# A change to a kernel

A Trainium2 kernel in raw Bass. Each change is traced through the code before it is run; then its result is given, and at the end why.

## The inputs

From the reference program:

~~~python
D_MODEL = 1024
BATCH = 1
SEQ = 1024
DEPTH = 1
DEC_BATCH = 8
DEC_SEQ = 1
PAST_LEN = 8192
PAGE_SIZE = 128
CONV_WIDTH = 3
CONV_A_WIDTH = D_MODEL // 2
SSM_WIDTH = D_MODEL // 2
SSM_GROUP = 16
SSM_GROUPS = SSM_WIDTH // SSM_GROUP
SSM_STATE = 64
D_FF = 2816
PLE_DIM = 256
NORM_EPS = 1e-6
DT_MIN = 1e-3
DT_MAX = 1e-1
IN_PROJ_WIDTH = 3 * CONV_A_WIDTH + SSM_WIDTH + 2 * D_MODEL
SPLITS = (CONV_A_WIDTH, 2 * CONV_A_WIDTH, 3 * CONV_A_WIDTH,
          3 * CONV_A_WIDTH + SSM_WIDTH, 3 * CONV_A_WIDTH + SSM_WIDTH + D_MODEL)
kernel_name = "hybrid_shortconv_s5_convffn_step"
~~~

## The kernel

This version passes the check below. Parts that the changes do not touch are left out, as marked.

~~~python
import math
from contextlib import ExitStack
import concourse.bass as bass
from concourse import mybir
F32 = mybir.dt.float32
F32R = mybir.dt.float32r
I32 = mybir.dt.int32
ALU = mybir.AluOpType
ACT = mybir.ActivationFunctionType
P = 128
D = 1024
SEQ = 1024
NB = 8
T = SEQ + NB
NCH = 3
TN = T // NCH
DT = D // P
CA = D // 2
CT = CA // P
FF = 2816
FT = FF // P
FP = FT // 2
PLE = 256
# ... lines 24 to 30 stand in the diff
NS = 64
CH = 8
NC = SEQ // CH
NBLK = NC // CH
UC = NC + NB
UW = NC + 2 * NB
SW = 2 * NB + NC
EPS = 1e-6
# ... lines 39 to 47 left out
K_MIX, K_FFN, K_PLE, K_CAW, K_CAB, K_DSK, K_FW, K_FB = 0, 8, 16, 24, 36, 40, 44, 110
# ... lines 49 to 56 left out
N_END, G_END = N_P6 + 12 * (FP - 1), G_P6 + 4 * (FP - 1)
N_DOWN_END = N_END + 3
N_P7, G_P7 = N_DOWN_END + DT, G_END + 3
N_PW0, N_G1 = N_P7 + 1, N_P7 + 2
N_P7L, G_P7L = N_P7 + 4, G_P7 + 2
N_P8 = N_P7L + 12
# ... lines 63 to 73 left out
M_PT = M_YO(CT)
M_OUT = M_PT + 5
# ... lines 76 to 85 left out
        self.eng, self.sem, self.n, self.i, self.per = eng, sem, 0, None, 0
    def link(self, ins):
        ins.then_inc(self.sem, 1)
        self.n += 1
        self.eng.wait_ge(self.sem, self.n if self.i is None else self.i * self.per + self.n)
# ... lines 91 to 96 left out
def decoder_step(nc, a, out):
    ctx = ExitStack()
    with ctx:
        def sem(name):
            return ctx.enter_context(nc.semaphore(name))
        base = (nc.sbuf_base + 31) // 32 * 32
        TB4 = 4 * T
        A0 = base
        B0 = A0 + 16 * TB4
        C0 = B0 + 8 * TB4
        D0 = C0 + 8 * TB4
        E0 = D0 + 8 * TB4
        def at(name, shape, off, dt=F32):
            return nc.alloc_sbuf_tensor_at(name, shape, dt, offset=off)
        XH = at("XH", [P, DT * T], A0, F32R)
        XL = at("XL", [P, DT * T], A0 + 8 * TB4, F32R)
        XLo = A0 + 8 * TB4
        VA1 = at("VEC1", [NK1, P], XLo + 4 * (7 * T + UCOL[2]))
        VA2 = at("VEC2", [NK2, P], XLo + 4 * (7 * T + UCOL[2]) + 512)
# ... lines 116 to 123 stand in the diff
        BB = at("BB", [P, 2, NJ, HG], B0 + 16384 + 9216)
        VA = at("VA", [P, 2 * CT * T], B0, F32R)
        TL = at("TL", [P, DT * T], B0, F32R)
        GH = at("GH", [P, 2 * T], B0, F32R)
        GL = at("GL", [P, 2 * T], B0 + 2 * TB4, F32R)
        PH = at("PH", [P, PT * T], B0 + 4 * TB4, F32R)
        PL = at("PL", [P, PT * T], B0 + 6 * TB4, F32R)
        SST = at("SST", [NB + 1, 2 * NJ * P], B0)
        AP = at("AP", [NJ, NPOW, P], C0)
        tiny0 = C0 + NPOW * 512
# ... lines 134 to 144 left out
        W1 = at("W1", [P, 2, NJ, P], C0)
        TO = at("TO", [P, G, P], C0 + 16384)
        WC = at("WC", [P, G, P], C0)
        TF = at("TF", [P, DT * T], C0)
        TH = at("TH", [P, DT * T], C0, F32R)
        DHW = at("DHW", [P, 2 * D], C0, F32R)
        DLW = at("DLW", [P, 2 * D], C0 + 8192, F32R)
        DST = at("DST", [P, 2, D], C0 + 16384)
        PST = at("PST", [P, DT, PLE], C0 + 24576)
        PHW = at("PHW", [P, 2 * D], C0 + 24576, F32R)
        PLW = at("PLW", [P, 2 * D], C0 + 16384, F32R)
        OST = at("OST", [NB + 2, CA + FF], C0)
        XT = at("XT", [P, DT * T], D0)
# ... lines 158 to 162 left out
        BBP = at("BBP", [P, 2, NJ, 2 * HG], B0 + 8192)
        APT = at("APT", [P, NPOW, NJ], D0 + 27776)
        YGH = at("YGH", [P, CT * T], D0, F32R)
        YGL = at("YGL", [P, CT * T], D0 + CT * TB4, F32R)
        VA_HI = (4, 6, 0, 2)
        RS = at("RS", [P, T], E0)
        W0 = E0 + TB4
        WST = at("WST", [P, 2, D], W0)
        WH = at("WH", [P, 2 * D], W0 + 8192, F32R)
        WL = at("WL", [P, 2 * D], W0 + 16384, F32R)
        T0 = W0 + 24576
        TA = at("TA", [P, T], T0)
        TBf = at("TB", [P, T], T0 + TB4)
        TC = at("TC", [P, T], T0 + 2 * TB4)
        SQ = (TC, TA, TBf)
        XS = at("XS", [NB, D], T0)
        BN = at("BN", [P, 2, NJ, HG], T0 + 2 * TB4)
        CTT = at("CTT", [P, 2, NJ, HG], tiny0 + 9280)
        ST1 = at("ST1", [P, 512], B0 + 3 * TB4)
        ST2 = at("ST2", [P, 512], B0 + 3 * TB4 + 2048)
        k0 = T0 + 3 * TB4
        IDN = at("IDN", [P, P], k0)
        ONES = at("ONES", [P, P], k0 + 512)
        KV = at("KV", [P, NK1 + NK2], k0 + 1024)
        CB = at("CB", [P, CT + FT, 2 * NB], k0 + 1024 + 544)
        LAST = at("LAST", [P, CT + FT, NB + 2], k0 + 1568 + 1664)
        FS = at("FS", [P, 2, NJ, NB + 1], k0 + 3232 + 1056)
        S0 = at("S0", [P, 2, NJ, NB], k0 + 4288 + 1152)
        PSS = at("PSS", [NB, PLE], k0 + 5440)
        US = at("US", [P, CT, NB], k0 + 5440 + 1024)
# ... lines 193 to 199 stand in the diff
        uscr = nc.dram_tensor("uscr", [CA, T], F32, kind="Internal").ap()
        yscr = nc.dram_tensor("yscr", [G, P, UC], F32, kind="Internal").ap()
        w2scr = nc.dram_tensor("w2scr", [P, 2, NJ, P], F32, kind="Internal").ap()
        sscr = nc.dram_tensor("sscr", [CT, P, 4, 2, UC], F32, kind="Internal").ap()
        s_idn = sem("s_idn")
        s_lam = sem("s_lam")
        s_vec = sem("s_vec")
# ... lines 207 to 212 left out
        s_mf = sem("s_mf")
        s_stage = [sem("s_stage0"), sem("s_stage1")]
        s_wh = sem("s_wh")
        s_wl = sem("s_wl")
        s_po = sem("s_po")
        s_ev = sem("s_ev")
# ... lines 219 to 272 left out
        s_gl = sem("s_gl")
        s_pc = sem("s_pc")
        s_dst = sem("s_dst")
        s_dh = sem("s_dh")
        s_dl = sem("s_dl")
        s_p = sem("s_p")
        s_ph = sem("s_ph")
# ... lines 280 to 287 stand in the diff
        block = ctx.enter_context(nc.Block())
        def set3(n):
            s = n % 2
            return PS[:, 3 * s:3 * s + 3, 0:TN]
# ... lines 292 to 299 stand in the diff
            return t[:, bass.ts(m, T)]
        def power_rows(eng, link, o, v, js, n, tmp, sign, between=()):
            nj = len(js)
            js = slice(js[0], js[-1] + 1)
            w = [APT[:, 0:2 * n, js].rearrange("p (k c) j -> p c j k", c=2)[:, c].unsqueeze(3).to_broadcast([P, nj, n, HG])
                 for c in range(2)]
            x = [v[:, c, js].unsqueeze(2).to_broadcast([P, nj, n, HG]) for c in range(2)]
            m4 = tmp[:, 0:nj * n * HG].rearrange("p (j k h) -> p j k h", j=nj, k=n)
            o4 = [o[:, c, js].rearrange("p j (k h) -> p j k h", k=n) for c in range(2)]
            add, sub = (ALU.add, ALU.subtract) if sign > 0 else (ALU.subtract, ALU.add)
# ... lines 310 to 318 left out
            return eng.tensor_tensor(o4[1], o4[1], m4, add)
        @block.sync
        def _(sp):
# ... lines 322 to 327 left out
            wgt = a["w_ple_gate"][0].rearrange("(k p) n -> p k n", p=P)
            wdn = a["w_down"][0].rearrange("(f p) n -> p f n", p=P)
            wpl = a["w_ple"][0].rearrange("(f p) n -> p f n", p=P)
            def load(slot, src, tiles=DT, off=0):
                dst = WST[:, slot, off * P:(off + tiles) * P].rearrange("p (k n) -> p k n", n=P)
                sp.dma_start(dst, src).then_inc(s_stage[slot], 16)
            def tiles_of(w, col):
                return w[:, :, bass.ts(col, P)]
# ... lines 336 to 356 left out
            for q in (2, 3):
                sp.wait_ge(s_wl, q - 1)
# ... lines 359 to 366 left out
            sp.dma_start(xscr.rearrange("m p t -> p m t"), XT[:, :].rearrange("p (m t) -> p m t", t=T)).then_inc(s_xsp, 16)
            def conv_group(g):
                q, part = divmod(g - G_P2, 3)
                sp.wait_ge(s_wl, g - 1)
# ... lines 371 to 405 left out
            sp.wait_ge(s_mf, M_G + 4)
# ... lines 407 to 421 left out
            def gate_load(m, i, j):
                sp.wait_ge(s_wl, i * 4 + (G_P3 + 2 * j - 1))
                load(0, tiles_of(win, m + IN_GA))
            def out_load(m, i, j):
                sp.wait_ge(s_wl, i * 4 + (G_P3 + 2 * j))
# ... lines 427 to 438 left out
            def y_loads(i):
# ... lines 440 to 445 left out
                for g in range(8):
                    sp.dma_start(TA[g * HG:(g + 1) * HG, 0:SEQ].rearrange("h (i c) -> h i c", c=NC),
                                 yscr[i * 8 + g].rearrange("(i h) c -> h i c", h=HG)[:, :, 0:NC]).then_inc(s_yl, 16)
                    sp.dma_start(TA[g * HG:(g + 1) * HG, SEQ:T], yscr[i * 8 + g, 0:HG, NC:UC]).then_inc(s_yl, 16)
                sp.dma_start(TBf[:, :], uscr[bass.ts(i, P), :]).then_inc(s_yl, 16)
# ... lines 451 to 456 left out
            with sp.Fori(0, DT) as m:
                sp.wait_ge(s_wl, m * 2 + (G_P4 - 1))
                load(0, tiles_of(win, m + IN_GS))
                sp.wait_ge(s_wl, m * 2 + G_P4)
                load(1, tiles_of(wgb, m), CT)
                load(1, tiles_of(wga, m), CT, CT)
            with sp.Fori(0, 4) as i:
                for j in range(2):
                    sp.wait_ge(s_wl, i * 2 + (G_P5 + j - 1))
                    load(j, tiles_of(wo, i * 2 + j))
                for j in range(2):
# ... lines 468 to 470 left out
                    sp.dma_start((TA, TBf)[j][:, :], xscr[i * 2 + j]).then_inc(s_xr[j], 16)
            sp.wait_ge(s_wl, G_A0 - 1)
            load(0, tiles_of(wup, 0))
            sp.wait_ge(s_wl, G_P6 - 1)
            load(G_P6 % 2, tiles_of(wup, FT))
            sp.wait_ge(s_po, N_P5 + DT)
# ... lines 477 to 479 left out
            with sp.Fori(0, FP - 1) as p:
                for j, col in ((1, p * 2 + 1), (2, p * 2 + (FT + 1)), (3, p * 2 + 2), (4, p * 2 + (FT + 2))):
                    sp.wait_ge(s_wl, p * 4 + (G_P6 + j - 1))
                    load((G_P6 + j) % 2, tiles_of(wup, col))
                    if j == 3:
                        sp.wait_ge(s_dl, p + 1)
                        sp.dma_start(DST[:, :, :], wdn[:, bass.ds(p * 2 + 2, 2), :]).then_inc(s_dst, 16)
            for j, col in ((1, FT - 1), (2, 2 * FT - 1)):
                sp.wait_ge(s_wl, G_END + j - 1)
                load((G_END + j) % 2, tiles_of(wup, col))
            for m in range(2):
                sp.wait_ge(s_wl, G_P7 + m - 1)
                load((G_P7 + m) % 2, tiles_of(wgt, m))
# ... lines 493 to 498 stand in the diff
                    load(j, tiles_of(wgt, i * 2 + (2 + j)))
            sp.wait_ge(s_mf, M_OUT + 15)
            sp.dma_start(out["conv_a_p"][0, 0], OST[0:2, 0:CA]).then_inc(s_so, 16)
            sp.dma_start(out["conv_a_s"][0, :, 1, :], OST[2:2 + NB, 0:CA]).then_inc(s_so, 16)
            sp.dma_start(out["conv_a_s"][0, :, 0, :], a["state_conv_a"][0, :, 1, :]).then_inc(s_so, 16)
            sp.dma_start(out["ffn_p"][0, 0], OST[0:2, CA:]).then_inc(s_so, 16)
            sp.dma_start(out["ffn_s"][0, :, 1, :], OST[2:2 + NB, CA:]).then_inc(s_so, 16)
            sp.dma_start(out["ffn_s"][0, :, 0, :], a["state_ffn_conv"][0, :, 1, :]).then_inc(s_so, 16)
            for c, part in enumerate(("re", "im")):
# ... lines 508 to 517 stand in the diff
                    sp.dma_start(out["y_sample"][:, 0, :], OUTT[t % NOUT][0:NB, :]).then_inc(s_or[t % NOUT], 16)
            for r in range(NOUT):
                sp.wait_ge(s_or[r], 16 * len(range(r, DT + 1, NOUT)))
            sp.wait_ge(s_so, 160)
        @block.gpsimd
        def _(pool):
            nc.gpsimd.memset(IDN[:, :], 0.0).then_inc(s_idn, 1)
            nc.gpsimd.memset(ONES[:, :], 1.0).then_inc(s_idn, 1)
            nc.gpsimd.memset(EP[:, :], EPS).then_inc(s_idn, 1)
            nc.gpsimd.memset(SSQ[:, :, :], 1.0).then_inc(s_idn, 1)
            pool.wait_ge(s_idn, 4)
            nc.gpsimd.affine_select(out=IDN[:, :], in_=IDN[:, :], compare_op=ALU.not_equal, fill=1.0, base=0,
                                    pattern=[[-1, P]], channel_multiplier=1).then_inc(s_idn, 1)
            def lo(g, slot, tiles=DT):
                pool.wait_ge(s_wh, g + 1)
                w = slice(slot * D, slot * D + tiles * P)
                nc.gpsimd.tensor_tensor(WL[:, w], WST[:, slot, 0:tiles * P], WH[:, w].bitcast(F32),
                                        ALU.subtract).then_inc(s_wl, 1)
            def add_squares(m, sq):
                pool.wait_ge(s_sq, m + 1)
                pool.wait_ge(s_acc, m + 1)
                nc.gpsimd.tensor_tensor(RS[:, :], RS[:, :], sq[:, :], ALU.add).then_inc(s_acc, 1)
# ... lines 540 to 544 left out
            for g in range(4):
                lo(g, g % 2)
            pool.wait_ge(s_xl1, NCH * DT)
            pool.wait_ge(s_xsp, 16)
            clear_u(0)
            lo(4, 0)
            lo(5, 1)
            lo(6, 0)
            pool.wait_ge(s_mf, M_AP[1] + 1)
# ... lines 554 to 560 left out
            with pool.Fori(0, DT) as m:
                lo(m * 2 + (G_P3 + 1), 1, CT)
                lo(m * 2 + (G_P3 + 2), 0)
            with pool.Fori(0, DT) as m:
                lo(m * 2 + (G_P4 + 1), 1)
                lo(m * 2 + (G_P4 + 2), 0)
            pool.wait_ge(s_ev, N_P4 + 3 * (DT - 1) + 1)
            nc.gpsimd.memset(RS[:, :], 0.0).then_inc(s_acc, 1)
            with pool.Fori(0, 4) as i:
                for j in range(2):
                    lo(i * 2 + (G_P5 + j + 1), (j + 1) % 2)
                    add_squares(i * 2 + j, TC)
# ... lines 573 to 576 left out
            lo(G_P6, G_P6 % 2)
            lo(G_P6 + 1, 0)
            with pool.Fori(0, FP - 1) as p:
                lo(p * 4 + (G_P6 + 2), 1)
                lo_down(p)
                for j in (2, 3, 4):
                    lo(p * 4 + (G_P6 + 1 + j), (G_P6 + 1 + j) % 2)
            lo(G_END + 2, 1)
            lo_down(FP - 1)
            lo(G_P7, 0)
            pool.wait_ge(s_dh, FP + 1)
            nc.gpsimd.tensor_tensor(PLW[:, :], DST[:, :, :].rearrange("p f n -> p (f n)"),
                                    PHW[:, :].bitcast(F32), ALU.subtract).then_inc(s_dl, 1)
            lo(G_P7 + 1, 1)
            for m in range(1, DT):
                pool.wait_ge(s_sq, DT + m)
# ... lines 593 to 600 stand in the diff
            copy = lambda o, i, f=ACT.Copy, **k: nc.scalar.activation(o, i, f, **k)
            def hi(g, slot, n_first, tiles=DT, i=None, per_trip=0):
                act.wait_ge(s_stage[slot], _stage_count(g, i, per_trip))
                if n_first is not None:
                    act.wait_ge(s_po, n_first)
                copy(WH[:, slot * D:slot * D + tiles * P], WST[:, slot, 0:tiles * P]).then_inc(s_wh, 1)
            def evict_misc(k, o, i, **kw):
                act.wait_ge(s_md, k + 1)
                copy(o, i, **kw).then_inc(s_mf, 1)
            def split_hi(count, xt, m, gain, sq, sums):
                if not isinstance(sums, int):
                    act.wait_ge(s_acc, sums)
                copy(tile(XH, m), xt, scale=gain).then_inc(s_xh, 1)
                if isinstance(sums, int):
                    act.wait_ge(s_acc, sums)
                copy(sq[:, :], xt, ACT.Square).then_inc(s_sq, 1)
            def rms(count, n):
                act.wait_ge(s_nm, count)
                copy(v3(RS[:, :]), set3(n + 1), ACT.Sqrt, bias=EP[:, :], scale=1.0 / D).then_inc(s_rt, 1)
# ... lines 620 to 624 left out
            X3 = XT[:, :].rearrange("p (m t) -> p m t", t=T)
            def x_evict(t):
                w = P if t < DT else NB
                act.wait_ge(s_xt, 2 * t + 1)
                copy(X3[:, 0:4, t * P:t * P + w], bank(0)[:, :].rearrange("p (m t) -> p m t", t=P)[:, :, 0:w]).then_inc(s_xe[0], 1)
            def split_x(c):
                for r in range(2):
                    act.wait_ge(s_xe[r], 3 * (c + 1))
                for m in range(DT):
                    copy(tile(XH, m)[:, UCOL[c]:UCOL[c + 1]], tile(XT, m)[:, UCOL[c]:UCOL[c + 1]],
                         scale=KV[:, K_MIX + m:K_MIX + m + 1]).then_inc(s_xh1, 1)
            def squares(first, end):
                for t in range(first, end):
                    act.wait_ge(s_xt, 2 * t + 2)
                    rows, ssq = (XN[:, t, :], SSQ[:, 0, t:t + 1]) if t < DT else (XS[:, :], SSQ[0:NB, 0, t:t + 1])
                    copy(rows, rows, ACT.Square, accum_out=ssq).then_inc(s_xq, 1)
            def roots(c):
                act.wait_ge(s_xq, 3 * c + 3)
                copy(SSQ[:, 1, 3 * c:3 * c + 3], SSQ[:, 0, 3 * c:3 * c + 3], ACT.Sqrt,
                     bias=EP[:, :], scale=1.0 / D).then_inc(s_xs, 1)
# ... lines 645 to 658 left out
            act.wait_ge(s_mf, M_VEC + 1)
# ... lines 660 to 669 left out
            for c in range(2):
# ... lines 671 to 675 left out
                last.then_inc(s_mf, 1)
# ... lines 677 to 685 left out
            copy(CS[:, :, :], KF[:, :, :], ACT.Sin).then_inc(s_sin, 1)
# ... lines 687 to 694 left out
            def raw_h(q):
                act.wait_ge(s_po, N_P2 + 3 * q + 1)
# ... lines 697 to 700 left out
                copy(v3(TBf[:, :]), set3(N_P2 + 3 * q)).then_inc(s_ev, 1)
            def tap(q):
# ... lines 703 to 707 left out
                copy(TA[:, :], TBf[:, :], ACT.Identity, scale=KV[:, K_CAW + 2 * CT + q:K_CAW + 2 * CT + q + 1],
                     bias=KV[:, K_CAB + q:K_CAB + q + 1]).then_inc(s_cb, 1)
# ... lines 710 to 713 left out
            act.wait_ge(s_xl1, NCH * DT)
# ... lines 715 to 730 left out
            def evict_y(q):
                for s in range(4):
# ... lines 733 to 740 left out
                    act.wait_ge(s_mf, k + 1)
                    act.dma_start(yscr[8 * q + 2 * s:8 * q + 2 * s + 2].rearrange("g p c -> p g c"), yt[:, :, :]).then_inc(landed, 16)
            def va_hi(q):
# ... lines 744 to 748 left out
                copy(tile(VA, VA_HI[q]), TA[:, :]).then_inc(s_vh, 1)
# ... lines 750 to 775 left out
            def tiles_p3(i):
                for j in range(2):
# ... lines 778 to 784 left out
                    copy(tile(TF, m), tile(TF, m), ACT.Sigmoid).then_inc(s_sa, 1)
# ... lines 786 to 794 left out
                copy(TC[:, SEQ:T], TA[:, SEQ:T], ACT.Gelu_apprx_tanh).then_inc(s_yg, 1)
# ... lines 796 to 798 left out
                copy(tile(YGH, i), TC[:, :]).then_inc(s_yg, 1)
# ... lines 800 to 803 left out
            with act.Fori(0, 4) as i:
                for j in range(2):
# ... lines 806 to 809 left out
                    copy(TA[:, :], TA[:, :], ACT.Sigmoid).then_inc(s_sg, 1)
                    act.wait_ge(s_po, i * 6 + (n + 2))
                    act.wait_ge(s_tf, i * 2 + (j + 1))
                    copy(v3(TBf[:, :]), set3(n + 1), ACT.Sigmoid).then_inc(s_ev, 1)
                    act.wait_ge(s_tf, i * 2 + (j + 2))
                    copy(tile(TH, i * 2 + j), TA[:, :]).then_inc(s_th, 1)
# ... lines 816 to 823 left out
            def hi_down(p, n_before):
                act.wait_ge(s_dst, p * 16 + 16)
                act.wait_ge(s_po, n_before)
                copy(DHW[:, :], DST[:, :, :].rearrange("p f n -> p (f n)")).then_inc(s_dh, 1)
            def conv_tap(f):
                act.wait_ge(s_fi, f + 1)
                copy(TBf[:, :], TA[:, :], ACT.Identity, scale=KV[:, bass.ds(f + (K_FW + 2 * FT), 1)],
                     bias=KV[:, bass.ds(f + K_FB, 1)]).then_inc(s_fb, 1)
            def gelu(f):
                act.wait_ge(s_fc, f + 1)
                copy(TBf[:, :], TBf[:, :], ACT.Gelu_apprx_tanh).then_inc(s_ge, 1)
            def split_g(f, j):
                act.wait_ge(s_g, f + 1)
                copy(tile(GH, j), TC[:, :]).then_inc(s_gh, 1)
# ... lines 838 to 853 left out
            def p_hi(k):
                act.wait_ge(s_md, M_PT + k + 1)
                if k < 4:
                    kk, h = divmod(k, 2)
                    copy(PH[:, kk * T + 512 * h:kk * T + 512 * (h + 1)], bank(M_PT + k)[:, :]).then_inc(s_ph, 1)
# ... lines 859 to 868 left out
            hi(G_P7, 0, N_END + 2)
# ... lines 870 to 873 left out
            copy(PHW[:, :], DST[:, :, :].rearrange("p f n -> p (f n)")).then_inc(s_dh, 1)
            for c in range(NCH):
                act.wait_ge(s_g, FT + c)
                copy(tile(GH, 1)[:, c * TN:(c + 1) * TN], TC[:, c * TN:(c + 1) * TN]).then_inc(s_gh, 1)
            hi(G_P7 + 1, 1, N_DOWN_END)
            for m in range(DT):
                act.wait_ge(s_ev, N_DOWN_END + m + 1)
                copy(tile(XH, m), tile(XT, m), scale=KV[:, K_PLE + m:K_PLE + m + 1]).then_inc(s_xh, 1)
                if m >= 4:
                    act.wait_ge(s_acc, DT + m - 1)
                if m == 0:
                    copy(RS[:, :], tile(XT, m), ACT.Square).then_inc(s_acc, 1)
                else:
                    copy(SQ[m % 3][:, :], tile(XT, m), ACT.Square).then_inc(s_sq, 1)
            def states_out(k):
                if k < 7:
                    w = 512 if k < 6 else 256
                    evict_misc(M_OUT + k, OST[:, 512 * k:512 * k + w], bank(M_OUT + k)[0:NB + 2, 0:w])
                else:
                    evict_misc(M_OUT + k, SST[:, 512 * (k - 7):512 * (k - 6)], bank(M_OUT + k)[0:NB + 1, :])
            def ple_gate(m, n):
                act.wait_ge(s_ev, n + 1)
                copy(TA[:, :], TA[:, :], ACT.Sigmoid).then_inc(s_sp, 1)
            rms(2, N_P7)
# ... lines 898 to 918 stand in the diff
            link = own.link
            tt, ts_, stt = nc.vector.tensor_tensor, nc.vector.tensor_scalar, nc.vector.scalar_tensor_tensor
            MAGIC = 12582912.0
            def exp_small(o, x, e1, e2, ei):
                link(ts_(x, x, -87.0, 88.0, ALU.max, ALU.min))
                link(ts_(e1, x, 1.0 / math.log(2.0), MAGIC, ALU.mult, ALU.add))
                link(ts_(e1, e1, MAGIC, None, ALU.subtract))
                link(stt(x, e1, -0.693359375, x, ALU.mult, ALU.add))
                link(stt(x, e1, 2.12194440e-4, x, ALU.mult, ALU.add))
                link(ts_(e2, x, 1.0 / 5040, None, ALU.mult))
                for d in (720, 120, 24, 6, 2, 1):
                    link(stt(e2, e2, 1.0 / d, x, ALU.add, ALU.mult))
                link(ts_(e1, e1, 127.0, 8388608.0, ALU.add, ALU.mult))
                link(nc.vector.tensor_copy(ei, e1))
                link(stt(o, e2, 1.0, ei.bitcast(F32), ALU.add, ALU.mult))
            X3 = XT[:, :].rearrange("p (m t) -> p m t", t=T)
# ... lines 935 to 939 left out
            def split_x(c):
                for r in range(2):
                    dve.wait_ge(s_xe[r], 3 * (c + 1))
                for m in range(DT):
                    u = slice(UCOL[c], UCOL[c + 1])
                    dve.wait_ge(s_xh1, DT * c + m + 1)
                    stt(tile(XL, m)[:, u], tile(XT, m)[:, u], KV[:, K_MIX + m:K_MIX + m + 1], tile(XH, m)[:, u].bitcast(F32),
                        ALU.mult, ALU.subtract).then_inc(s_xl1, 1)
            def inverse_roots(c):
                dve.wait_ge(s_xs, c + 1)
                r = SSQ[:, 1, 3 * c:3 * c + 3]
                nc.vector.reciprocal(r, r).then_inc(s_rs, 1)
# ... lines 952 to 978 left out
            ts_(KF[:, :, :], KF[:, :, :], -3.1415925, 3.1415925, ALU.max, ALU.min).then_inc(s_ang, 1)
# ... lines 980 to 983 left out
            def split_lo(count, xt, m, gain):
                dve.wait_ge(s_xh, count + 1)
                stt(tile(XL, m), xt, gain, tile(XH, m).bitcast(F32), ALU.mult, ALU.subtract).then_inc(s_xl, 1)
            def evict_u(q):
                n = N_U + q
                dve.wait_ge(s_po, n + 1)
                if q >= 2:
                    dve.wait_ge(s_us[q - 2], 32)
                if q == 0:
                    dve.wait_ge(s_mf, M_RS[2] + 1)
# ... lines 994 to 1045 left out
            def scaled(n, o, wait_n=None):
                dve.wait_ge(s_po, (n if wait_n is None else wait_n) + 1)
                tt(v3(o), set3(n), v3(RS[:, :]), ALU.mult).then_inc(s_ev, 1)
# ... lines 1049 to 1059 left out
            dve.wait_ge(s_mf, M_AP[0] + 1)
# ... lines 1061 to 1137 left out
            def conv_c(q):
                n = N_P2 + 3 * q + 1
                dve.wait_ge(s_po, n + 1)
                dve.wait_ge(s_ev, n)
                tt(v3(TBf[:, :]), set3(n), v3(TBf[:, :]), ALU.mult).then_inc(s_ev, 1)
                dve.wait_ge(s_ev, n + 1)
                tt(TBf[:, :], TBf[:, :], TC[:, :], ALU.mult).then_inc(s_ci, 1)
                dve.wait_ge(s_ci, q + 1)
                nc.vector.tensor_copy(LAST[:, q, :], TBf[:, SEQ - 2:T])
            def conv_b(q):
# ... lines 1148 to 1150 left out
                dve.wait_ge(s_po, n + 1)
                tt(v3(TA[:, :]), set3(n), v3(TA[:, :]), ALU.mult).then_inc(s_ev, 1)
            def va_lo(q):
                dve.wait_ge(s_vh, q + 1)
                tt(tile(VA, VA_HI[q] + 1), TA[:, :], tile(VA, VA_HI[q]).bitcast(F32), ALU.subtract).then_inc(s_vl, 1)
# ... lines 1156 to 1168 left out
            dve.wait_ge(s_mf, M_IN(CT))
# ... lines 1170 to 1187 left out
            nc.vector.tensor_copy(SSC[:, 0:1], EP[:, :]).then_inc(s_yl2, 1)
            with dve.Fori(0, 4) as i:
                own.enter(i, 2)
                for j in range(2):
# ... lines 1192 to 1201 left out
                    dve.wait_ge(s_po, i * 4 + (n + 2))
                    tt(v3(tf), set3(n + 1), v3(tf), ALU.mult).then_inc(s_ev, 1)
                dve.wait_ge(s_yg, i * 3 + 3)
                tt(tile(YGL, i), TC[:, :], tile(YGH, i).bitcast(F32), ALU.subtract).then_inc(s_yl2, 1)
                own.leave(4)
            dve.wait_ge(s_yl2, CT + 1)
            nc.vector.tensor_copy(SSC[:, 0:1], EP[:, :]).then_inc(s_tf, 1)
            nc.vector.tensor_copy(SSC[:, 1:2], EP[:, :]).then_inc(s_tl, 1)
            with dve.Fori(0, 4) as i:
                own.enter(i, 2)
                for j in range(2):
# ... lines 1213 to 1217 left out
                    dve.wait_ge(s_po, i * 6 + (n + 3))
                    tt(v3(TBf[:, :]), set3(n + 2), v3(TBf[:, :]), ALU.mult).then_inc(s_ev, 1)
# ... lines 1220 to 1222 left out
                    tt(TA[:, :], TA[:, :], tile(TF, m), ALU.add).then_inc(s_tf, 1)
                    dve.wait_ge(s_th, i * 2 + (j + 1))
                    tt(tile(TL, m), TA[:, :], tile(TH, m).bitcast(F32), ALU.subtract).then_inc(s_tl, 1)
                own.leave(4)
            with dve.Fori(0, 4) as i:
                for j in range(2):
# ... lines 1229 to 1231 left out
                    dve.wait_ge(s_po, i * 2 + (n + 1))
                    tt(v3(tile(XT, m)), set3(n), v3((TA, TBf)[j][:, :]), ALU.add).then_inc(s_ev, 1)
                    split_lo(i * 2 + j, tile(XT, m), m, KV[:, bass.ds(m + K_FFN, 1)])
            recip(1)
            def up_a(f, n, wait_n):
                dve.wait_ge(s_po, wait_n + 1)
                if not isinstance(f, int) or f:
                    dve.wait_ge(s_fc, f)
                tt(v3(TA[:, :]), set3(n), v3(RS[:, :]), ALU.mult).then_inc(s_ev, 1)
                dve.wait_ge(s_ev, wait_n + 1)
                nc.vector.tensor_copy(LAST[:, bass.ds(f + CT, 1), :].rearrange("p t n -> p (t n)"),
                                      TA[:, SEQ - 2:T]).then_inc(s_fi, 1)
            def conv_a(f):
                dve.wait_ge(s_fb, f + 1)
                conv(TBf, TA, f + CT, f, FT, K_FW).then_inc(s_fc, 1)
            def up_b(f, j, n, wait_n):
                dve.wait_ge(s_gl, f + 1)
                scaled(n, TC[:, :], wait_n)
                dve.wait_ge(s_ev, wait_n + 1)
                dve.wait_ge(s_ge, f + 1)
                tt(TC[:, :], TC[:, :], TBf[:, :], ALU.mult).then_inc(s_g, 1)
                dve.wait_ge(s_gh, f + 1)
                tt(tile(GL, j), TC[:, :], tile(GH, j).bitcast(F32), ALU.subtract).then_inc(s_gl, 1)
            def down(n, wait_n, ms):
                for m in ms:
                    dve.wait_ge(s_po, wait_n + (m + 1))
                    xm = v3(tile(XT, m))
                    tt(xm, set3(n + m), xm, ALU.add).then_inc(s_ev, 1)
            dve.wait_ge(s_acc, DT + 1)
            nc.vector.tensor_copy(SSC[:, 2:3], EP[:, :]).then_inc(s_gl, 1)
# ... lines 1262 to 1275 left out
            def p_lo(k):
                dve.wait_ge(s_ph, k + 1)
                if k < 4:
                    kk, h = divmod(k, 2)
                    w = slice(kk * T + 512 * h, kk * T + 512 * (h + 1))
                    tt(PL[:, w], bank(M_PT + k)[:, :], PH[:, w].bitcast(F32), ALU.subtract).then_inc(s_mf, 1)
                else:
                    w3 = lambda t: t.rearrange("p (k t) -> p k t", t=T)[:, :, SEQ:T]
                    tt(w3(PL[:, :]), bank(M_PT + k)[:, 0:2 * NB].rearrange("p (k t) -> p k t", t=NB),
                       w3(PH[:, :].bitcast(F32)), ALU.subtract).then_inc(s_mf, 1)
# ... lines 1286 to 1294 left out
            for c in range(NCH):
                u = slice(c * TN, (c + 1) * TN)
                n = N_END + 2
                if c < NCH - 1:
                    dve.wait_ge(s_pc, c + 1)
                else:
                    dve.wait_ge(s_po, n + 1)
                tb = tt(TC[:, u], PS[:, 3 * (n % 2) + c, 0:TN], RS[:, u], ALU.mult)
                if c < NCH - 1:
# ... lines 1304 to 1308 left out
                tt(TC[:, u], TC[:, u], TBf[:, u], ALU.mult).then_inc(s_g, 1)
                dve.wait_ge(s_gh, FT + c)
                tt(tile(GL, 1)[:, u], TC[:, u], tile(GH, 1)[:, u].bitcast(F32), ALU.subtract).then_inc(s_gl, 1)
            for m in range(DT + 3):
                if m < DT:
                    down(N_DOWN_END, N_DOWN_END, (m,))
                if m >= 3:
                    split_lo(DT + m - 3, tile(XT, m - 3), m - 3, KV[:, K_PLE + m - 3:K_PLE + m - 2])
            recip(2)
            def ple(m, n_g, n_p, wg, wp):
                dve.wait_ge(s_po, wg + 1)
                tt(v3(TA[:, :]), set3(n_g), v3(RS[:, :]), ALU.mult).then_inc(s_ev, 1)
                dve.wait_ge(s_sp, m + 1)
                dve.wait_ge(s_po, wp + 1)
                if not isinstance(m, int) or m:
                    dve.wait_ge(s_xo, m)
                tt(v3(TBf[:, :]), set3(n_p), v3(TA[:, :]), ALU.mult).then_inc(s_ev, 1)
                dve.wait_ge(s_ev, wp + 1)
# ... lines 1327 to 1346 stand in the diff
            def product(n, wait_n, slot_off, ks, xh, xl, ready=None, wh=WH, wl=WL):
                if not isinstance(wait_n, int) or wait_n >= 2:
                    pe.wait_ge(s_ev, wait_n - 1)
                last = None
                for k in range(ks):
                    if ready is not None:
                        ready(k)
                    w = slice(slot_off + k * P, slot_off + (k + 1) * P)
                    for r, (ww, xx) in enumerate(((wh, xh), (wh, xl), (wl, xh))):
                        for c in range(NCH):
                            cols = slice(k * T + c * TN, k * T + (c + 1) * TN)
                            last = mm(PS[:, 3 * (n % 2) + c, 0:TN], ww[:, w], xx[:, cols],
                                      start=(k == 0 and r == 0), stop=(k == ks - 1 and r == 2))
                last.then_inc(s_po, 1)
            def group(g):
                pe.wait_ge(s_wl, g + 1)
            def misc(k):
                if k >= 2:
                    pe.wait_ge(s_mf, k - 1)
                return bank(k)
            def sum_squares(n, tiles):
# ... lines 1368 to 1371 left out
                for c in range(NCH):
                    last = mm(PS[:, 3 * ((n + 1) % 2) + c, 0:TN], ONES[:, :], RS[:, c * TN:(c + 1) * TN], start=True, stop=True)
# ... lines 1374 to 1388 left out
            def u_chunk(n, c, first):
# ... lines 1390 to 1392 left out
                for k in range(DT):
                    if first:
                        pe.wait_ge(s_xl1, DT * c + k + 1)
                    ws = slice(n * D + k * P, n * D + (k + 1) * P)
# ... lines 1397 to 1399 left out
                if c == NCH - 1:
                    last.then_inc(s_po, 1)
            def u_product(q):
# ... lines 1403 to 1405 left out
                for k in range(DT):
                    ws = slice((q % 2) * D + k * P, (q % 2) * D + (k + 1) * P)
# ... lines 1408 to 1412 left out
                last.then_inc(s_po, 1)
# ... lines 1414 to 1532 left out
            def out_a(n, wait_n, g):
# ... lines 1534 to 1543 left out
                last.then_inc(s_po, 1)
            def gate(n, wait_n, g):
                group(g)
                product(n, wait_n, 0, DT, XH, XL)
# ... lines 1548 to 1561 left out
            def glu(n, wait_n, g):
                group(g)
                product(n + 1, wait_n + 1, D, CT, YGH, YGL, lambda k: pe.wait_ge(s_yl2, k + 2))
                product(n + 2, wait_n + 2, D + CT * P, CT, YGH, YGL)
# ... lines 1566 to 1574 left out
            with pe.Fori(0, 4) as i:
                for j in range(2):
                    group(i * 2 + (G_P5 + j))
                    product(N_P5 + j, i * 2 + (N_P5 + j), j * D, DT, TH, TL, lambda k: pe.wait_ge(s_tl, k + 2))
            group(G_A0)
            def product_lo_last(n, slot_off, count, tiles):
                pe.wait_ge(s_ev, n - 1)
                for lo in range(2):
                    for k in range(DT):
                        pe.wait_ge(s_xl if lo else s_xh, count + k + 1)
# ... lines 1585 to 1591 left out
                last.then_inc(s_po, 1)
# ... lines 1593 to 1602 left out
            def down_out(n, wait_n, m, xh, xl, wh=DHW, wl=DLW, ready=None):
# ... lines 1604 to 1613 left out
                last.then_inc(s_po, 1)
            def product_columns(n, slot_off):
                pe.wait_ge(s_ev, n - 1)
                for c in range(NCH):
# ... lines 1618 to 1622 left out
                    last.then_inc(s_pc if c < NCH - 1 else s_po, 1)
            def down_columns(n):
                pe.wait_ge(s_gl, FT)
                for k in range(2):
                    for m in range(2):
# ... lines 1628 to 1636 left out
                        if k == 1:
                            last.then_inc(s_po, 1)
# ... lines 1639 to 1656 left out
            for j in range(3):
                group(G_END + j)
                if j < 2:
                    product(N_END + j, N_END + j, ((G_END + j) % 2) * D, DT, XH, XL)
                else:
                    product_columns(N_END + j, ((G_END + j) % 2) * D)
# ... lines 1663 to 1665 left out
            group(G_P7)
            product_lo_last(N_P7, 0, DT, 2 * DT + 1)
            def states_out(k):
                b = misc(M_OUT + k)
# ... lines 1670 to 1677 left out
            for k in range(8):
                states_out(k)
            rms_read(2)
            pe.wait_ge(s_dl, FP + 1)
            down_out(N_PW0, N_PW0, 0, PH, PL, PHW, PLW)
            for k in range(8, 15):
                states_out(k)
# ... lines 1685 to 1706 stand in the diff
        "ffn_conv_w", "ffn_conv_b", "w_down", "norm_ple", "w_ple_gate", "w_ple", "norm_final"]
_OUTS = [("y_prompt", (1, SEQ, D)), ("y_sample", (NB, 1, D)),
         ("conv_a_p", (1, 1, 2, CA)), ("ssm_re_p", (1, 1, G, NS)), ("ssm_im_p", (1, 1, G, NS)),
         ("ffn_p", (1, 1, 2, FF)),
         ("conv_a_s", (1, NB, 2, CA)), ("ssm_re_s", (1, NB, G, NS)), ("ssm_im_s", (1, NB, G, NS)),
         ("ffn_s", (1, NB, 2, FF))]
def kernel(**inputs):
# ... lines 1714 to 1727 left out
~~~

## The check

Each version is built for the chip and then run in the instruction-level simulator with its race detector on. The run must end, and the outputs must be finite and agree with the reference within bounds. A version can fail by a data race, a semaphore race, a deadlock, NaN or inf, wrong values, a read of memory that it has not written, or a refusal by the build. The simulator fills memory that was never written with NaN and refuses most reads of bytes that still belong to an earlier tile.

## Change 1, to the kernel above

~~~diff
--- before.py
+++ after.py
@@ -24,7 +24,7 @@
 PT = PLE // P
 XSTEPS = (0, 1, 2, 3, 4, 5, 6, 8)
 UCOL = (0, 384, 768, T)
-NOUT = 4
+NOUT = 6
 G = 32
 NJ = G // 2
 HG = 16
@@ -116,8 +116,10 @@
         CN = at("CN", [P, 2, 4, 2, NS], E0 + TB4 + 24576 + TB4)
         CBN = at("CBN", [2 * NB, CA + FF], B0 + 16384)
         S0N = at("S0N", [NB, 2, NJ * P], B0)
-        OUTT = [at(f"OUTT{i}", [P, D], A0 + 4096 * i) for i in range(NOUT)]
-        GF = at("GF", [P, D], A0 + NOUT * 4096)
+        OUTT = [at(f"OUTT{i}", [P, D], (C0 + 4096 * i) if i < 4 else (B0 + 4096 * (i - 2))) for i in range(NOUT)]
+        SQA = at("SQA", [P, T], B0)
+        GFC = at("GFC", [P, DT], B0 + TB4)
+        RT = at("RT", [P, 2, 12], B0 + TB4 + 32)
         XN = at("XN", [P, DT, D], B0)
         W1T = at("W1T", [P, 2, NJ, CH * HG], B0)
         MT = at("MT", [P, NJ * (CH + 1) * HG], B0 + 16384)
@@ -193,7 +195,6 @@
         SSQ = at("SSQ", [P, 2, 16], k0 + 5440 + 1024)
         YST = [at(f"YST{b}", [P, 2, UC], D0 + 30464 + 8 * UC * b) for b in range(2)]
         EP = at("EP", [P, 1], k0 + 6464 + 128)
-        TSC = at("TSC", [P, 8], T0)
         SSC = at("SSC", [P, 4], k0 + 6592 + 32)
         PS = ctx.enter_context(nc.psum_tensor("PS", [P, 8, 512], F32))
         xscr = nc.dram_tensor("xscr", [DT, P, T], F32, kind="Internal").ap()
@@ -280,8 +281,21 @@
         s_sp = sem("s_sp")
         s_xo = sem("s_xo")
         s_gf = sem("s_gf")
+        s_q7 = sem("s_q7")
+        s_qa = sem("s_qa")
+        s_xg = sem("s_xg")
+        s_tg = sem("s_tg")
+        s_tp = sem("s_tp")
+        s_ta = sem("s_ta")
+        s_tsg = sem("s_tsg")
+        s_xend = sem("s_xend")
+        s_q8 = sem("s_q8")
+        s_g8 = sem("s_g8")
+        s_sm = sem("s_sm")
         s_ss = sem("s_ss")
-        s_ot = sem("s_ot")
+        s_ri = sem("s_ri")
+        s_tt = sem("s_tt")
+        s_oe = [sem("s_oe0"), sem("s_oe1")]
         s_or = [sem(f"s_or{i}") for i in range(NOUT)]
         s_so = sem("s_so")
         s_out = sem("s_out")
@@ -292,8 +306,13 @@
         def bank(k):
             return PS[:, 6 + k % 2, :]
         def out_banks(t):
-            b = (6, 0, 2, 4)[t % 4]
-            return PS[0:P if t < DT else NB, b:b + 2, :]
+            a, step = ((6, 1), (0, 3), (1, 3))[t % 3]
+            return PS[0:P if t < DT else NB, a:a + step + 1:step, :]
+        def halves(t):
+            return OUTT[t % NOUT][0:P if t < DT else NB, :].rearrange("p (a b) -> p a b", a=2)
+        def token_sums(t):
+            return PS[0:P if t < DT else NB, 2, 400 + t:401 + t]
+        LAST_COLS = [slice(UCOL[c], UCOL[c + 1]) for c in range(NCH)]
         def v3(t):
             return t.rearrange("p (c n) -> p c n", n=TN)
         def tile(t, m):
@@ -493,6 +512,9 @@
                 if m == 0:
                     sp.wait_ge(s_dl, FP)
                     sp.dma_start(DST[:, :, :], wpl).then_inc(s_dst, 16)
+            sp.wait_ge(s_po, N_P7)
+            sp.dma_start(GFC[:, :], a["norm_final"].rearrange("(t p) -> p t", p=P),
+                         allow_slow_non_contiguous=True).then_inc(s_gf, 16)
             with sp.Fori(0, 3) as i:
                 for j in range(2):
                     sp.wait_ge(s_wl, i * 2 + (G_P7L + j - 1))
@@ -508,10 +530,8 @@
                 half = SST[:, c * NJ * P:(c + 1) * NJ * P]
                 sp.dma_start(out[f"ssm_{part}_p"][0].rearrange("b g p -> b (g p)"), half[0:1, :]).then_inc(s_so, 16)
                 sp.dma_start(out[f"ssm_{part}_s"][0].rearrange("b g p -> b (g p)"), half[1:1 + NB, :]).then_inc(s_so, 16)
-            sp.wait_ge(s_po, N_P8)
-            sp.dma_start(GF[:, :], a["norm_final"].rearrange("(o n) -> o n", o=1).to_broadcast([P, D])).then_inc(s_gf, 16)
             for t in range(DT + 1):
-                sp.wait_ge(s_ev, N_P8 + t + 1)
+                sp.wait_ge(s_oe[t % 2], t // 2 + 1)
                 if t < DT:
                     sp.dma_start(out["y_prompt"][0, t * P:(t + 1) * P, :], OUTT[t % NOUT][:, :]).then_inc(s_or[t % NOUT], 16)
                 else:
@@ -593,8 +613,13 @@
                 pool.wait_ge(s_acc, DT + m + 1)
                 nc.gpsimd.tensor_tensor(RS[:, :], RS[:, :], SQ[m % 3][:, :], ALU.add).then_inc(s_acc, 1)
             lo(G_P7L, 0)
-            for g in range(G_P7L + 1, G_P7 + DT):
-                lo(g, g % 2)
+            for m in range(1, DT - 1):
+                if m + 2 < DT:
+                    lo(G_P7 + m + 2, m % 2)
+                pool.wait_ge(s_q7, m + 1)
+                if m > 1:
+                    pool.wait_ge(s_qa, m - 1)
+                nc.gpsimd.tensor_tensor(SQA[:, :], SQA[:, :], TC[:, :], ALU.add).then_inc(s_qa, 1)
         @block.scalar
         def _(act):
             own = _Steps(act, s_ac)
@@ -898,21 +923,63 @@
             hi(G_P7L, 0, N_PW0)
             for k in range(15):
                 states_out(k)
+            def squares_and_gain(m):
+                act.wait_ge(s_xo, m + 1)
+                if m == 0:
+                    act.wait_ge(s_po, N_P7)
+                    act.wait_ge(s_gf, 16)
+                if m > 1:
+                    act.wait_ge(s_qa, m - 1)
+                copy((TC if m else SQA)[:, :], tile(XT, m), ACT.Square).then_inc(s_q7, 1)
+                copy(tile(XT, m), tile(XT, m), scale=GFC[:, m:m + 1]).then_inc(s_xg, 1)
+            def last_gate(c):
+                u = LAST_COLS[c]
+                act.wait_ge(s_ta, c + 1)
+                copy(TA[:, u], TA[:, u], ACT.Sigmoid).then_inc(s_tsg, 1)
+            def last_squares(c):
+                u, x7 = LAST_COLS[c], tile(XT, DT - 1)[:, LAST_COLS[c]]
+                act.wait_ge(s_xend, c + 1)
+                act.wait_ge(s_qa, DT - 2)
+                copy(TC[:, u], x7, ACT.Square).then_inc(s_q8, 1)
+                copy(x7, x7, scale=GFC[:, DT - 1:DT]).then_inc(s_g8, 1)
+            def token_roots(g):
+                act.wait_ge(s_sm, g + 1)
+                for t in range(3 * g, 3 * g + 3):
+                    if t in (3 * g, DT):
+                        k = min(3, DT - t) if t < DT else 1
+                        w = P if t < DT else NB
+                        last = copy(RT[0:w, 0, t:t + k], PS[0:w, 2, 400 + t:400 + t + k], ACT.Sqrt,
+                                    bias=EP[0:w, :], scale=1.0 / D)
+                last.then_inc(s_ss, 1)
+            def out_act(t):
+                act.wait_ge(s_tt, t + 1)
+                act.wait_ge(s_ri, t // 3 + 1)
+                if t >= NOUT:
+                    act.wait_ge(s_or[t % NOUT], 16 * (t // NOUT))
+                copy(halves(t), out_banks(t), scale=RT[:, 1, t:t + 1]).then_inc(s_oe[1], 1)
             ple_gate(0, N_P7)
             ple_gate(1, N_G1)
-            for m in range(2, DT):
+            squares_and_gain(0)
+            for m in range(2, DT - 1):
                 n = N_P7L + 2 * (m - 2)
-                if m + 1 < DT:
-                    hi(G_P7 + m + 1, (m + 1) % 2, n)
+                hi(G_P7 + m + 1, (m + 1) % 2, n)
                 ple_gate(m, n)
-            for t in range(DT + 1):
-                w = P if t < DT else NB
-                act.wait_ge(s_po, N_P8 + t + 1)
-                if t >= 4:
-                    act.wait_ge(s_ev, N_P8 + t - 3)
-                ssq, root = (TSC[0:w, k + t % 4:k + t % 4 + 1] for k in (0, 4))
-                own.link(copy(TC[0:w, 0:D], out_banks(t).rearrange("p a b -> p (a b)"), ACT.Square, accum_out=ssq))
-                copy(root, ssq, ACT.Sqrt, bias=EP[0:w, :], scale=1.0 / D).then_inc(s_ss, 1)
+                squares_and_gain(m - 1)
+            squares_and_gain(DT - 2)
+            last_gate(0)
+            last_squares(0)
+            last_gate(1)
+            token_roots(0)
+            last_squares(1)
+            copy(SSC[:, 3:4], EP[:, :], ACT.Sigmoid)
+            out_act(1)
+            last_gate(2)
+            token_roots(1)
+            last_squares(2)
+            out_act(3)
+            token_roots(2)
+            out_act(5)
+            out_act(7)
         @block.vector
         def _(dve):
             own = _Steps(dve, s_dv)
@@ -1327,20 +1394,51 @@
                 tt(tile(XT, m), tile(XT, m), TBf[:, :], ALU.add).then_inc(s_xo, 1)
             ple(0, N_P7, N_PW0, N_P7, N_PW0)
             ple(1, N_G1, N_G1 + 1, N_G1, N_G1 + 1)
-            with dve.Fori(0, 3) as i:
+            with dve.Fori(0, 2) as i:
                 for j in range(2):
                     n = N_P7L + 2 * j
                     ple(i * 2 + (2 + j), n, n + 1, i * 4 + n, i * 4 + (n + 1))
-            dve.wait_ge(s_gf, 16)
-            for t in range(DT + 1):
-                w = P if t < DT else NB
-                root = TSC[0:w, 4 + t % 4:5 + t % 4]
-                dve.wait_ge(s_ss, t + 1)
+            n = N_P7L + 8
+            ple(DT - 2, n, n + 1, n, n + 1)
+            n = N_P7L + 10
+            def last_scaled(c):
+                u = LAST_COLS[c]
+                dve.wait_ge(s_tg, c + 1)
+                tt(TA[:, u], PS[:, 3 * (n % 2) + c, 0:u.stop - u.start], RS[:, u], ALU.mult).then_inc(s_ta, 1)
+            def last_added(c):
+                u, x7 = LAST_COLS[c], tile(XT, DT - 1)[:, LAST_COLS[c]]
+                dve.wait_ge(s_tsg, c + 1)
+                dve.wait_ge(s_tp, c + 1)
+                dve.wait_ge(s_xo, DT - 1)
+                link(tt(TBf[:, u], PS[:, 3 * ((n + 1) % 2) + c, 0:u.stop - u.start], TA[:, u], ALU.mult))
+                tt(x7, x7, TBf[:, u], ALU.add).then_inc(s_xend, 1)
+            def inverse_token_roots(g):
+                dve.wait_ge(s_ss, g + 1)
+                if g < 2:
+                    nc.vector.reciprocal(RT[:, 1, 3 * g:3 * g + 3], RT[:, 0, 3 * g:3 * g + 3]).then_inc(s_ri, 1)
+                else:
+                    nc.vector.reciprocal(RT[0:NB, 1, DT:DT + 1], RT[0:NB, 0, DT:DT + 1])
+                    nc.vector.reciprocal(RT[:, 1, 6:DT], RT[:, 0, 6:DT]).then_inc(s_ri, 1)
+            def out_dve(t):
+                dve.wait_ge(s_tt, t + 1)
+                dve.wait_ge(s_ri, t // 3 + 1)
                 if t >= NOUT:
                     dve.wait_ge(s_or[t % NOUT], 16 * (t // NOUT))
-                link(nc.vector.reciprocal(root, root))
-                stt(OUTT[t % NOUT][0:w, :], out_banks(t).rearrange("p a b -> p (a b)"), root, GF[0:w, :],
-                    ALU.mult, ALU.mult).then_inc(s_ev, 1)
+                w = P if t < DT else NB
+                ts_(halves(t), out_banks(t), RT[0:w, 1, t:t + 1], None, ALU.mult).then_inc(s_oe[0], 1)
+            for c in range(2):
+                last_scaled(c)
+                last_added(c)
+            inverse_token_roots(0)
+            out_dve(0)
+            last_scaled(2)
+            out_dve(2)
+            last_added(2)
+            inverse_token_roots(1)
+            out_dve(4)
+            inverse_token_roots(2)
+            out_dve(6)
+            out_dve(8)
         @block.tensor
         def _(pe):
             mm, tr = nc.tensor.matmul, nc.tensor.transpose
@@ -1685,22 +1783,69 @@
             group(G_P7 + 1)
             product(N_G1, N_G1, D, DT, XH, XL)
             down_out(N_G1 + 1, N_G1 + 1, 1, PH, PL, PHW, PLW)
-            for m in range(2, DT):
+            for m in range(2, DT - 1):
                 n = N_P7L + 2 * (m - 2)
                 group(G_P7 + m)
                 product(n, n, (m % 2) * D, DT, XH, XL)
                 down_out(n + 1, n + 1, m, PH, PL, PHW, PLW)
-            pe.wait_ge(s_mf, M_OUT + 15)
-            for t in range(DT + 1):
+            n = N_P7L + 10
+            def last_gate(c):
+                w, u = UCOL[c + 1] - UCOL[c], UCOL[c]
+                if c == 0:
+                    pe.wait_ge(s_ev, n - 1)
+                for k in range(DT):
+                    ws = slice(D + k * P, D + (k + 1) * P)
+                    for r, (ww, xx) in enumerate(((WH, XH), (WH, XL), (WL, XH))):
+                        last = mm(PS[:, 3 * (n % 2) + c, 0:w], ww[:, ws], xx[:, k * T + u:k * T + u + w],
+                                  start=(k == 0 and r == 0), stop=(k == DT - 1 and r == 2))
+                last.then_inc(s_tg, 1)
+            def last_p(c):
+                w, u = UCOL[c + 1] - UCOL[c], UCOL[c]
+                if c == 0:
+                    pe.wait_ge(s_ev, n)
+                for k in range(2):
+                    ws = slice(k * D + (DT - 1) * P, k * D + DT * P)
+                    for r, (ww, xx) in enumerate(((PHW, PH), (PHW, PL), (PLW, PH))):
+                        last = mm(PS[:, 3 * ((n + 1) % 2) + c, 0:w], ww[:, ws], xx[:, k * T + u:k * T + u + w],
+                                  start=(k == 0 and r == 0), stop=(k == 1 and r == 2))
+                last.then_inc(s_tp, 1)
+            def square_sums(g):
+                pe.wait_ge(s_qa, DT - 2)
+                pe.wait_ge(s_q8, g + 1)
+                for t in range(3 * g, 3 * g + 3):
+                    cols = slice(t * P, min(t * P + P, T))
+                    mm(token_sums(t), SQA[:, cols], ONES[:, 0:1], start=True, stop=False)
+                    last = mm(token_sums(t), TC[:, cols], ONES[:, 0:1], start=False, stop=True)
+                last.then_inc(s_sm, 1)
+            def out_turn(t):
                 w = P if t < DT else NB
-                if t:
-                    pe.wait_ge(s_ev, max(N_P8, N_P8 + t - 3))
+                pe.wait_ge(s_xg, DT - 1)
+                pe.wait_ge(s_g8, t // 3 + 1)
+                if t >= 3:
+                    pe.wait_ge(s_oe[(t - 3) % 2], (t - 3) // 2 + 1)
+                elif t:
+                    pe.wait_ge(s_xend, t)
                 for m in range(DT):
-                    if t == 0:
-                        pe.wait_ge(s_xo, m + 1)
                     last = tr(out_banks(t)[:, m // 4, (m % 4) * P:(m % 4 + 1) * P],
                               XT[:, m * T + t * P:m * T + t * P + w], IDN[:, :])
-                last.then_inc(s_po, 1)
+                last.then_inc(s_tt, 1)
+            group(G_P7 + DT - 1)
+            for c in range(2):
+                last_gate(c)
+                last_p(c)
+            square_sums(0)
+            pe.wait_ge(s_mf, M_OUT + 15)
+            out_turn(0)
+            out_turn(1)
+            last_gate(2)
+            square_sums(1)
+            out_turn(2)
+            last_p(2)
+            for t in range(3, 6):
+                out_turn(t)
+            square_sums(2)
+            for t in range(6, DT + 1):
+                out_turn(t)
 _INS = ["x_prompt", "x_sample", "p_prompt", "p_sample", "state_conv_a", "state_ssm_re", "state_ssm_im",
         "state_ffn_conv", "norm_mix", "w_in", "conv_a_w", "conv_a_b", "w_out_a", "log_dt", "lam_re", "lam_im",
         "b_re", "b_im", "c_re", "c_im", "d_skip", "w_glu_a", "w_glu_b", "w_o", "norm_ffn", "w_up",
~~~

### Trace

1. Hunks, in order.
- NOUT goes from 4 to 6.
- OUTT[0..3] move to C0 + 4096·i, and OUTT[4..5] to B0 + 8192 and B0 + 12288. GF is removed. SQA is new at B0, GFC at B0 + TB4, RT at B0 + TB4 + 32.
- TSC is removed.
- New semaphores are s_q7, s_qa, s_xg, s_tg, s_tp, s_ta, s_tsg, s_xend, s_q8, s_g8, s_sm, s_ri, s_tt and s_oe[2], and s_or gains two with NOUT. s_ot is removed.
- out_banks now picks banks (6,7), (0,3), (1,4). token_sums uses bank 2, columns 400 to 408.
- sync: the GFC load follows `sp.wait_ge(s_po, N_P7)`. The GF load is removed, and stores wait on s_oe.
- gpsimd: lo calls are interleaved with sums into SQA.
- scalar, vector, tensor: the last gate runs by column chunk, squares are summed by ONES matmuls, and the outputs are scaled by RT.

2. Layout of B0. TB4 = 4·1032 = 4128 bytes. SQA is 0..4128, GFC (8 floats) 4128..4160, RT (24 floats) 4160..4256, OUTT[4] 8192..12288, OUTT[5] 12288..16384. GH and GL cover 0..16512, and PH starts at 16512. PH and PL are still read by `last_p`, and nothing new reaches byte 16512, so they are safe. GH and GL are last read by the down products. `sp.wait_ge(s_po, N_P7)` counts past those (N_P7 = N_DOWN_END + DT), so GFC is ordered after them, and so is SQA through the same wait in `squares_and_gain(0)`.

3. Another resident of B0 is `SST = at("SST", [NB + 1, 2 * NJ * P], B0)`, which no hunk alters. Its row is 2·16·128·4 = 16384 bytes on partitions 0..8. It is live late: `states_out(k)` for k = 7..14 copies into `SST[:, 512 * (k - 7):512 * (k - 6)]`, and sync stores it after `sp.wait_ge(s_mf, M_OUT + 15)`. So SST shares bytes with SQA, GFC, RT, OUTT[4] and OUTT[5] on partitions 0..8. Is each pair ordered?

4. GFC against SST. Evict k = 9 writes SST columns 1024..1536, bytes 4096..6144, which cover GFC's 4128..4160. The GFC DMA writes all 128 partitions of those bytes and increments s_gf on landing. On scalar the sequence is `hi(G_P7L, 0, N_PW0)`, then `states_out` 0..14. The only printed wait on s_gf is `act.wait_ge(s_gf, 16)` in `squares_and_gain(0)`, after ple_gate(1), so after every states_out. `evict_misc` waits only `s_md`.
Does something indirect order them? `hi(G_P7L)` needs s_stage from a load that sync issues after the GFC DMA. That orders the issue. The Trainium skill states that completion is not FIFO per issuing engine. The reverse order fails: sync reaches the GFC DMA on s_wl, s_dl and s_po N_P7, and nothing there follows the evictions. A DMA write and a ScalarE write to the same bytes therefore have no wait on `s_gf` between them. In either order one party loses data. If SST lands last, GFC on partitions 0..8 holds state values. If GFC lands last, SST holds gains.

5. SQA against the SST store. `squares_and_gain(0)` writes SQA, bytes 0..4128 on all partitions, once s_xo reaches 1. In sync the store comes after `with sp.Fori(0, 3) as i:`, whose last trip (i = 2, j = 1) waits s_wl ≥ 4 + G_P7L. That means lo(G_P7 + 5) is finished, which needs hi(G_P7 + 5), issued by scalar at m = 4. Scalar has queued squares_and_gain(0) before that. So the SST DMA reads after the first 4128 bytes per row have been overwritten. The first 1032 state values of each row (nearly all "re" for g·p < 1032) are wrong in ssm_re. This is certain on values. Later SQA additions by gpsimd (`SQA + TC`) are also not held back by the store.

6. OUTT against OST. `OST = at("OST", [NB + 2, CA + FF], C0)` takes 3328·4 = 13312 bytes on ten partitions, C0..C0+13312. OUTT[0..3] cover C0..C0+16384. sync stores OST with DMAs that increment s_so, and the only printed wait on s_so is the final `sp.wait_ge(s_so, 160)`. `out_dve(0)` waits `s_tt` and `s_ri`. `out_turn(0)` waits `s_mf` M_OUT+15, which shows that OST was written, not that its DMA reads are done. `out_act(1)` is the same for OUTT[1]. For t < 6 no s_or wait applies. These reads and writes are unordered, a race. Earlier OUTT lay in XH, away from OST and SST. `out_dve(4)` and `out_act(5)` race with the SST stores in the same way.

7. Gate loop, trips by hand. gpsimd m = 1: lo(G_P7+3), then s_q7 ≥ 2, add, s_qa = 1. scalar at m = 2 runs hi(G_P7+3) first, then squares_and_gain(1), so both advance. m = 4: squares_and_gain(3) waits s_qa ≥ 2, which gpsimd gives after squares_and_gain(2). gpsimd m = 6: no lo, s_q7 ≥ 7, s_qa ends at 6 = DT − 2, the value square_sums awaits. No cycle is seen.

8. Output semaphores. s_oe[0] counts t = 0,2,4,6,8 from vector, and s_oe[1] counts t = 1,3,5,7 from scalar. Sync waits t//2 + 1, which matches. s_ri reaches 3 for groups of three. OUTT reuse at t = 6 waits s_or[0] ≥ 16, which closes slot 0. The final s_or counts are 2,2,2,1,1,1, which agree with `range(r, DT + 1, NOUT)`.

9. PSUM. Does `token_roots(0)` reading bank 2 meet a PE write there? last_gate(2) or last_p(2), by the parity of N_P7L, writes bank 2 columns 0..264. `last_gate(2)` has no printed wait on s_ss, and the constants that fix the parity are left out. A bank conflict is possible there, not settled.

10. Operands. The GFC load is a plain DMA with `allow_slow_non_contiguous`, scale operands are [P, 1], and ts_ reads one PSUM input. No refusal is evident.

11. Weighing. The GFC DMA and the SST evictions come first and have no wait on `s_gf` between them. OST and SST stores against OUTT follow. The overwritten SST rows would give wrong states if no detector existed, but the race should be reported before outputs are compared. The forecast is a data race, with wrong values as the alternative.

Verdict before the run: it fails with a data race (chance of passing: 4 in 100).

### Result

The version read memory that it had not written, or went out of bounds.

~~~text
RuntimeError: Attempt to read data for sbuf tensor GFC_63 (id: 20) accessed memory that's potentially conflicting with
  - SST_75 (line 110, 
~~~

## Trying a fix

Step 4 found it: the message, cut after "line 110,", names `GFC_63` against `SST_75`, whose k = 9 eviction covers GFC's bytes. GFC needs other bytes, which RT can share; steps 5 and 6 show SQA and OUTT needing an earlier state store and a wait on `s_so`.

~~~diff
--- before.py
+++ after.py
@@ -119,6 +119,6 @@
         OUTT = [at(f"OUTT{i}", [P, D], (C0 + 4096 * i) if i < 4 else (B0 + 4096 * (i - 2))) for i in range(NOUT)]
         SQA = at("SQA", [P, T], B0)
-        GFC = at("GFC", [P, DT], B0 + TB4)
-        RT = at("RT", [P, 2, 12], B0 + TB4 + 32)
+        GFC = at("GFC", [P, DT], B0 + 16384)
+        RT = at("RT", [P, 2, 12], B0 + 16384 + 32)
         XN = at("XN", [P, DT, D], B0)
         W1T = at("W1T", [P, 2, NJ, CH * HG], B0)
@@ -516,8 +516,7 @@
             sp.dma_start(GFC[:, :], a["norm_final"].rearrange("(t p) -> p t", p=P),
                          allow_slow_non_contiguous=True).then_inc(s_gf, 16)
-            with sp.Fori(0, 3) as i:
-                for j in range(2):
-                    sp.wait_ge(s_wl, i * 2 + (G_P7L + j - 1))
-                    load(j, tiles_of(wgt, i * 2 + (2 + j)))
+            for j in range(2):
+                sp.wait_ge(s_wl, G_P7L + j - 1)
+                load(j, tiles_of(wgt, 2 + j))
             sp.wait_ge(s_mf, M_OUT + 15)
             sp.dma_start(out["conv_a_p"][0, 0], OST[0:2, 0:CA]).then_inc(s_so, 16)
@@ -531,4 +530,8 @@
                 sp.dma_start(out[f"ssm_{part}_p"][0].rearrange("b g p -> b (g p)"), half[0:1, :]).then_inc(s_so, 16)
                 sp.dma_start(out[f"ssm_{part}_s"][0].rearrange("b g p -> b (g p)"), half[1:1 + NB, :]).then_inc(s_so, 16)
+            with sp.Fori(0, 2) as i:
+                for j in range(2):
+                    sp.wait_ge(s_wl, i * 2 + (G_P7L + j + 1))
+                    load(j, tiles_of(wgt, i * 2 + (4 + j)))
             for t in range(DT + 1):
                 sp.wait_ge(s_oe[t % 2], t // 2 + 1)
@@ -929,4 +932,5 @@
                     act.wait_ge(s_po, N_P7)
                     act.wait_ge(s_gf, 16)
+                    act.wait_ge(s_so, 160)
                 if m > 1:
                     act.wait_ge(s_qa, m - 1)
~~~

GFC and RT fill exactly the 128 bytes between SST's end at 16384 and PH at 16512. The first two gate loads let Scalar finish its evictions, so the earlier stores should not deadlock. All ten stores give `s_so` 160 before SQA, and `s_q7`, `s_qa` and `s_tt` carry that order to OUTT. Load counts stay the same. The main risk is a hidden fault, such as bank 2 shared by token sums and the last chunk. Chance of passing: 77 in 100.

The patched version failed with a data race.

~~~text
PsumBankConflict: PSUM bank conflict (core 0): Activation READ(PS) and the earlier PE WRITE(PS) both use PSUM bank 2, partitions 0-31, and nothing orders them: the earlier instruction is PE instruction #9676 and engine Activation is only synchronized with PE instructions through #9657. Two engines may not access one 2048-byte PSUM bank within the same 32-partition quadrant at the same time, reads included and whether or not their bytes overlap (here partitions 0-127 on PE and 0-127 on Activation): the bank is one single-ported RAM per partition and the hardware does not arbitrate. On trn2 the NEFF runs to completion and NRT reports TRAINIUM_NC_ERROR_TYPE_PSUM_COLLISION (NRT_EXEC_COMPLETED_WITH_ERR, code 1004), a colliding read can return corrupted data and a colliding Activation or DVE write is mostly dropped; measured for every pairing of a PE write, an Activation read or write and a DVE read or write in one block, clean across quadrants and across banks. Order the two with a semaphore wait, or put them on different banks. (neuron-cc's scheduler fences such pairs, in a pass concours
~~~

### A second try, on top of the first

The first try's fault is gone: no SBUF conflict is reported, and a race that it hid shows. The message, cut at "concours", sets an Activation read of bank 2 against PE write #9676, with Activation synchronised only through PE #9657. `token_roots(0)` waits for `s_sm`, given by `square_sums(0)`. Two `out_turn` calls later `last_gate(2)` writes bank `3 * (n % 2) + 2`. A write only 19 numbers later leaves no room for that gate's 72 matmuls, so likely it is this gate's, with n even. The change put `token_sums` in bank 2 without a wait. The same slip is `square_sums(1)` against `last_scaled(2)` reading there, and `square_sums(2)` against `token_roots(1)`. PE must wait for each reader. Banks 0, 1, 3, 4, 6 and 7 are taken by turns and 5 by `last_p(2)`, so waits suit better than moving.

~~~diff
--- before.py
+++ after.py
@@ -1798,4 +1798,6 @@
                 if c == 0:
                     pe.wait_ge(s_ev, n - 1)
+                if c == NCH - 1:
+                    pe.wait_ge(s_ss, 1)
                 for k in range(DT):
                     ws = slice(D + k * P, D + (k + 1) * P)
@@ -1815,4 +1817,8 @@
                 last.then_inc(s_tp, 1)
             def square_sums(g):
+                if g == 1:
+                    pe.wait_ge(s_ta, NCH)
+                if g:
+                    pe.wait_ge(s_ss, g)
                 pe.wait_ge(s_qa, DT - 2)
                 pe.wait_ge(s_q8, g + 1)
~~~

Every reader of bank 2 now finishes before PE writes it again, and through PE the Scalar and Vector reads are ordered too. The waits should close no cycle: `token_roots(0)` needs only `square_sums(0)`, `last_scaled(2)` needs the gate and turn 0, and `token_roots(1)` needs turn 1 and `square_sums(1)`. The output turns already wait for their banks' readers. What remains is a further fault after this point, in left-out lines or in the final values. Chance of passing: 84 in 100.

The patched version passed the check.

The run bears out waits for bank 2's readers and, with them, the moved buffers and earlier stores; no hunk was tested alone, nor the version on a chip. It cures both faults, giving up overlap of stores with `SQA` and of root reads with the last gate. "that gate's 72 matmuls" should be 24, still above 19. "`token_roots(0)` needs only `square_sums(0)`" omits Scalar's preceding `last_gate(1)` and `last_squares(0)`. The even n was inferred. "The same slip" is wrong for `square_sums(2)` against `token_roots(1)`: PE already waits there for `s_q8` to reach 3, and `last_squares(2)` gives that third count after `token_roots(1)` in Scalar's order. The added wait on `s_ss` in `square_sums` is therefore redundant. The waits that the cure needs are `s_ss` in `last_gate(2)` and `s_ta` in `square_sums(1)`.

## Why change 1 failed

The first deciding rule is the check's own: most reads of bytes that still belong to an earlier tile are refused. Before the change, `GF` lay past the OUTT buffers from A0, away from `SST`. A chip would be harmed too if the eviction landed last: partitions 0..8 would be scaled by state values (not run).

The second is the Trainium skill's PSUM rule: two engines' accesses to one bank and quadrant need ordering, disjoint columns included. Before, `accum_out` summed squares into SBUF.

The trace in hindsight. Step 4 found the exact pair, but step 11 filed it as a race: "the race should be reported before outputs are compared". Step 4 had itself written "If SST lands last, GFC on partitions 0..8 holds state values". The load's last wait is `s_po` at N_P7, which can pass before product N_P7 is done, while the PE issues `states_out(9)` after that product and `down_out(N_PW0, N_PW0, 0, PH, PL, PHW, PLW)`. So the eviction was likely last, and since `hi(G_P7L, 0, N_PW0)` ahead of it waits for a 16-engine load that sync issues after the GFC DMA on the same queue, it was also ordered after that DMA: the stated check refuses such a read.

Step 5's overwrite of `SST` by `SQA` holds, but "nearly all" misleads: every one of the 1032 values is "re", and they are about half of the 2048 "re" values per row. Step 6's unordered stores hold. In the patched version the `s_so` wait before `SQA` is written closes both.

Step 9 left too much open. With either parity, `last_gate(2)` or `last_p(2)` writes bank 2, and neither is ordered behind the `token_roots` read nearest it. The second run reported such a conflict once the first fault was gone, and the patched version closes it with the wait on `s_ss` in `last_gate(2)`. Step 9 missed a second pair: with n even, `square_sums(1)` writes bank 2 with no order after the Vector read in `last_scaled(2)`. The wait on `s_ta` closes that one.

To carry over. When a change places a newly loaded buffer over an older tensor's bytes, find that tensor's last write and last read or store and require the load to follow them; if the older tensor's write is instead ordered after the load, the first read of the new buffer is what this check can refuse. When it places sums in a PSUM bank that a matmul also uses, look for an order from each reader of the bank on another engine to the next write in the same quadrants, whatever the columns. The order may be a direct wait, or a wait for a later compute instruction of the reader's engine.
